# A change to a kernel

A Trainium2 kernel in Tile for eight cores. Each change is traced through the code before it is run; then its result is given, and at the end why.

## The inputs

From the reference program:

~~~python
D_MODEL = 1024
BATCH = 1
SEQ = 2048
DEPTH = 1
LRU_W = 256
LRU_BLOCKS = 4
LRU_BLOCK_W = LRU_W // LRU_BLOCKS
LRU_C = 8.0
CONV_W = 4
MLSTM_HEADS = 4
MLSTM_HEAD_DIM = 64
MLSTM_W = MLSTM_HEADS * MLSTM_HEAD_DIM
MLSTM_CHUNK = 64
SB_HEADS = 4
SB_HEAD_DIM = 64
SB_W = SB_HEADS * SB_HEAD_DIM
SB_BLOCK = 128
FF = ((8 * D_MODEL // 3 + 255) // 256) * 256
EPS = 1e-6
SPLIT_SIZES = (LRU_W, LRU_W, 2 * MLSTM_W, MLSTM_W, MLSTM_W, MLSTM_HEADS, MLSTM_HEADS,
               SB_W, SB_W, SB_W, D_MODEL, D_MODEL, D_MODEL)
IN_COLS = sum(SPLIT_SIZES)
kernel_name = "hybrid_rglru_mlstm_stickbreaking_block"
_drawn_inputs = setup_float32
def setup_float32(seed: int = 0) -> dict:
    key = jax.random.key(0)
    ks = jax.random.split(key, 24)
    f32 = jnp.float32
    D = D_MODEL
    def nrm(k, shape, fan_in):
        return jax.random.normal(k, shape, f32) * (fan_in ** -0.5)
    a0 = jax.random.uniform(ks[8], (DEPTH, LRU_W), f32, 0.9, 0.999)
    s0 = a0 ** (1.0 / LRU_C)
    lru_lambda = jnp.log(s0) - jnp.log1p(-s0)
    fg_b = (jnp.linspace(3.0, 6.0, MLSTM_HEADS, dtype=f32)[None, :]
            + 0.1 * jax.random.normal(ks[11], (DEPTH, MLSTM_HEADS), f32))
    return {
        "x": jax.random.normal(ks[0], (BATCH, SEQ, D), f32),
        "norm_mix_g": 1.0 + 0.02 * jax.random.normal(ks[1], (DEPTH, D), f32),
        "w_in": nrm(ks[2], (DEPTH, D, IN_COLS), D),
        "conv_lru_w": nrm(ks[3], (DEPTH, CONV_W, LRU_W), CONV_W),
        "lru_wa": nrm(ks[4], (DEPTH, LRU_BLOCKS, LRU_BLOCK_W, LRU_BLOCK_W), LRU_BLOCK_W),
        "lru_ba": 0.02 * jax.random.normal(ks[5], (DEPTH, LRU_W), f32),
        "lru_wx": nrm(ks[6], (DEPTH, LRU_BLOCKS, LRU_BLOCK_W, LRU_BLOCK_W), LRU_BLOCK_W),
        "lru_bx": 0.02 * jax.random.normal(ks[7], (DEPTH, LRU_W), f32),
        "lru_lambda": lru_lambda,
        "conv_mlstm_w": nrm(ks[9], (DEPTH, CONV_W, 2 * MLSTM_W), CONV_W),
        "mlstm_ig_b": 0.1 * jax.random.normal(ks[10], (DEPTH, MLSTM_HEADS), f32),
        "mlstm_fg_b": fg_b,
        "w_out_lru": nrm(ks[12], (DEPTH, LRU_W, D), LRU_W),
        "w_out_mlstm": nrm(ks[13], (DEPTH, MLSTM_W, D), MLSTM_W),
        "w_out_sb": nrm(ks[14], (DEPTH, SB_W, D), SB_W),
        "w_o": nrm(ks[15], (DEPTH, D, D), D),
        "norm_ffn_g": 1.0 + 0.02 * jax.random.normal(ks[16], (DEPTH, D), f32),
        "w_ffn_in": nrm(ks[17], (DEPTH, D, 2 * FF), D),
        "w_ffn_out": nrm(ks[18], (DEPTH, FF, D), FF),
        "final_norm_g": 1.0 + 0.02 * jax.random.normal(ks[19], (D,), f32),
    }
def setup_float32(seed=0):
    import zlib
    import numpy as np
    out = dict(_drawn_inputs(seed))
    spreads = {}
    factors = {'norm_mix_g': 4.175,
     'lru_ba': 8.0,
     'lru_bx': 8.0,
     'mlstm_ig_b': 134.801,
     'norm_ffn_g': 4.13,
     'final_norm_g': 22.714}
    for name, (base, spread) in spreads.items():
        noise = np.random.default_rng([zlib.crc32(name.encode()), seed]).standard_normal(out[name].shape)
        drawn = base * np.exp(spread * noise) if base else spread * noise
        out[name] = __import__('jax').numpy.asarray(drawn.astype(out[name].dtype))
    for name, factor in factors.items():
        out[name] = (out[name] * factor).astype(out[name].dtype)
    return out
def setup_inputs():
    return {k: jnp.asarray(v).astype(jnp.bfloat16) for k, v in setup_float32(0).items()}
~~~

## The kernel

This version passes the check below. Parts that the changes do not touch are left out, as marked.

~~~python
import ml_dtypes
import numpy as np
import concourse.bass as bass
from concourse import mybir
from concourse.kernels.custom_comms.operand import get_peer_info
from concourse.libnrt import PhysicalAddress, logical_to_physical_core_id
AF = mybir.ActivationFunctionType
ALU = mybir.AluOpType
AX = mybir.AxisListType
BF = mybir.dt.bfloat16
F32 = mybir.dt.float32
GROUPS = [list(range(8))]
NEG = -1.0e30
EPS = 1e-6
FF = 2816
def input_shard_spec():
    return {}
def _consts():
    i = np.arange(128)
    ident = np.eye(128, dtype=np.float32)
    negtri = -(i[:, None] > i[None, :]).astype(np.float32)
    negones = -np.ones((128, 128), np.float32)
# ... lines 23 to 26 left out
    for half in range(2):
        ok = i[:, None] < (64 * half + r)[None, :]
        sb.append(np.concatenate([np.where(ok, 0.0, NEG), ok.astype(np.float64)], 1))
    sb = np.stack(sb).astype(ml_dtypes.bfloat16)
    core = np.arange(8)
    pre = (core[None, :] < core[:, None]).astype(np.float32)
    sbp = np.stack([sb[c % 2] for c in range(8)])
    prep = np.broadcast_to(pre[:, None, :], (8, 128, 8)).copy()
    sel = np.zeros((128, 6 * 128 + 128), np.float32)
    for h in range(4):
# ... lines 37 to 46 left out
def kernel(tc, ins, outs):
# ... lines 48 to 59 left out
    wp = es.enter_context(tc.tile_pool(name="wp", bufs=6))
    cp = es.enter_context(tc.tile_pool(name="cp", bufs=1))
    pp = es.enter_context(tc.tile_pool(name="pp", bufs=4, space=bass.MemoryType.PSUM))
    flip = [0]
    def psum(name, tag="ps"):
        return pp.tile([128, 512], F32, tag=tag, name=name)
    def psum2(name):
        flip[0] ^= 1
        return psum(name, ("ps", "g")[flip[0]])
    kp_es = ExitStack()
    kp = kp_es.enter_context(tc.tile_pool(name="kp", bufs=1))
    sp = kp_es.enter_context(tc.tile_pool(name="sp", bufs=1))
    xp_es = ExitStack()
    xp = xp_es.enter_context(tc.tile_pool(name="xp", bufs=1))
    pid = nc.sync.partition_id()
    epst = cp.tile([128, 1], F32, name="epst")
    nc.vector.memset(epst[:], EPS)
    dum = cp.tile([128, 1], F32, name="dum")
    nc.scalar.activation(out=dum[:], in_=epst[:], func=AF.Sqrt)
    wz = cp.tile([128, 512], BF, name="wz")
    nc.vector.memset(wz[:], 0.0)
    def warm(n):
        ps = psum2("warm")
        for _ in range(n):
            nc.tensor.matmul(ps[:], lhsT=wz[:, 0:128], rhs=wz[:], start=True, stop=True)
    warm(12)
    x_sb = cp.tile([128, 2, 1024], BF, name="x_sb")
    for r in range(2):
        nc.sync.dma_start(out=x_sb[:, r, :], in_=x[0, bass.ds(pid * 256 + r * 128, 128), :])
    cb = cp.tile([128, 4, 128], BF, name="cb")
    nc.scalar.dma_start(out=cb[:], in_=cb_d[:, :].rearrange("p (a b) -> p a b", a=4))
    ident, negtri, negones, dmask = (cb[:, i, :] for i in range(4))
    g1b = sp.tile([128, 1024], BF, name="g1b", tag="e2")
    nc.sync.dma_start(out=g1b[:], in_=ins["norm_mix_g"].broadcast_to([128, 1024]))
    xhh = sp.tile([3, 2, 1024], BF, name="xhh", tag="e4")
    xh, hh = xhh[:, 0, :], xhh[:, 1, :]
    nc.sync.dma_start(out=xh, in_=x[0, bass.ds((pid * 256 + 2045) % 2048, 3), :])
    pre = cp.tile([128, 8], F32, name="pre")
    nc.sync.dma_start(out=pre[:], in_=prep_d[bass.ds(pid, 1), :, :].rearrange("o p c -> p (o c)"))
    def wtile(name):
        return wp.tile([128, 4096], BF, tag="w", name=name)
    def wload(name, c0, n=512, after=None):
        t = wtile(name)
        if after is not None:
            nc.sync.dma_start(out=t[0:1, 0:8], in_=after)
            nc.sync.dma_start(out=t[0:1, 2048:2056], in_=after)
        v = t[:, 0:8 * n].rearrange("p (k c) -> p k c", k=8)
        for q in range(2):
            nc.sync.dma_start(out=v[:, 4 * q:4 * q + 4], in_=w_in[:, 4 * q:4 * q + 4, c0:c0 + n])
        return v
# ... lines 110 to 113 left out
    prow = xp.tile([32, 128], BF, name="prow")
    nc.gpsimd.memset(prow[:], 0.0)
    def param_rows(r0, ap, n):
        nc.sync.dma_start(out=prow[r0:r0 + n, :], in_=ap)
# ... lines 118 to 122 left out
    smask = cp.tile([128, 128], BF, name="smask")
    nc.sync.dma_start(out=smask[:], in_=sbp_d[bass.ds(pid, 1), :, :].rearrange("o p c -> p (o c)"))
    wif0 = xp.tile([128, 8, 8], BF, name="wif0")
    with nc.allow_non_contiguous_dma(reason="8 gate columns"):
        nc.gpsimd.dma_start(out=wif0[:], in_=w_in[:, :, 1536:1544])
    wbd = kp.tile([128, 2, 2, 128], BF, name="wbd")
# ... lines 129 to 133 left out
    ifb = cp.tile([64, 1], BF, name="ifb")
# ... lines 135 to 138 left out
    fgb = cp.tile([128, 1024], BF, name="fgb")
    g2b = cp.tile([128, 1024], BF, name="g2b")
    zo = cp.tile([128, 2], F32, name="zo")
    nc.gpsimd.memset(zo[:, 0:1], 0.0)
    nc.gpsimd.memset(zo[:, 1:2], 1.0)
    wif = kp.tile([128, 8, 64], BF, name="wif")
    nc.gpsimd.memset(wif[:], 0.0)
    pay = kp.tile([128, 136], F32, name="pay")
    nc.gpsimd.memset(pay[:, 134:136], 0.0)
    aw = xp.tile([36, 256], F32, name="aw")
    nc.gpsimd.memset(aw[:], 0.0)
    V1 = xp.tile([128, 2, 4, 65], BF, name="V1")
    nc.gpsimd.memset(V1[:, :, :, 64:65], 1.0)
    nM3 = xp.tile([68, 256], BF, name="nM3")
    nc.gpsimd.memset(nM3[:], 0.0)
    nMr = xp.tile([4, 256], F32, name="nMr")
    nMb = xp.tile([4, 256], BF, name="nMb")
    Cb = kp.tile([128, 2, 2, 65], BF, name="Cb")
    nc.gpsimd.memset(Cb[:], 0.0)
    ar = kp.tile([68, 256], F32, name="ar")
    nc.gpsimd.memset(ar[:], 0.0)
    junk = cp.tile([128, 1024], BF, name="junk")
    def root(src, n=1):
        p = src.shape[0]
        rs = cp.tile([p, 1], F32, name="rs", tag="rs%d" % p, bufs=4)
        nc.scalar.activation(out=rs[:], in_=src, func=AF.Sqrt, scale=1.0 / 1024, bias=epst[0:p, :])
        nc.vector.reciprocal(out=rs[:], in_=rs[:])
        return rs[:]
    act_order = tc.manual_schedule(engines={mybir.EngineType.Activation})
    act_order.__enter__()
    hT = cp.tile([128, 8, 260], BF, name="hT", tag="hT")
    ss = cp.tile([128, 2], F32, name="ss")
    ssh = cp.tile([3, 1], F32, name="ssh")
    rs1 = []
    for r in range(2):
        nc.scalar.activation(out=junk[:], in_=x_sb[:, r, :], func=AF.Square, accum_out=ss[:, r:r + 1])
        rs1.append(root(ss[:, r:r + 1]))
    hx = cp.tile([128, 2, 1024], BF, name="hx")
    def norm_s(xs, rs, g, r):
        for n in range(2):
            c = slice(n * 512, n * 512 + 512)
            nc.vector.scalar_tensor_tensor(out=hx[:, r, c], in0=xs[:, c], scalar=rs, in1=g[:, c], op0=ALU.mult, op1=ALU.mult)
    def norm_T(dst, r):
        for n in range(2):
            tp = psum2("tp")[:].bitcast(BF)[:, 0:512].rearrange("p (k c) -> p k c", k=4)
            for k in range(4):
                nc.tensor.transpose(tp[:, k, :], hx[:, r, (4 * n + k) * 128:(4 * n + k + 1) * 128], ident)
            if n:
                nc.vector.tensor_copy(out=dst[:, 4 * n:4 * n + 4, :], in_=tp)
            else:
                nc.scalar.copy(dst[:, 4 * n:4 * n + 4, :], tp)
    for r in range(2):
        norm_s(x_sb[:, r, :], rs1[r], g1b, r)
        norm_T(hT[:, :, 3 + 128 * r:131 + 128 * r], r)
        warm(4)
    def projT(ps, wv, c0, m, n0, n):
        for k in range(8):
            nc.tensor.matmul(ps, lhsT=wv[:, k, c0:c0 + m], rhs=hT[:, k, n0:n0 + n], start=k == 0, stop=k == 7)
# ... lines 197 to 200 left out
    rcv = sp.tile([64, 8, 640], BF, name="rcv", tag="r10")
    snd = sp.tile([64, 8, 640], BF, name="snd", tag="t12")
    for kind in (1, 2, 0):
        for i in range(2):
            ps = psum2("kqv")
            projT(ps[:, 0:256], wsbv if kind == 2 else wsqk, i * 128 + (256 if kind == 1 else 0), 128, 3, 256)
            for hp in range(2):
# ... lines 208 to 216 left out
                else:
                    o = 0 if kind == 1 else 256
                    nc.vector.tensor_copy(out=snd[:, 2 * h, o:o + 256], in_=src)
                    nc.scalar.copy(snd[:, 2 * h + 1, o:o + 256], src)
    def exchange(dst, src, **kw):
        with tc.collective(replica_groups=GROUPS, shared_outs=[dst], sems=1) as cc:
            inc = cc.remote_dma_broadcast_einops(dst, src, remote_sem=cc.sems[0], **kw)
            cc.wait_inc(cc.sems[0], inc, acquire=[dst])
    nc.scalar.activation(out=hh, in_=hh, func=AF.Copy, scale=rsh)
    nc.gpsimd.tensor_copy(out=wif[:, :, 0:4], in_=wif0[:, :, 0:4])
    nc.gpsimd.tensor_copy(out=wif[:, :, 32:36], in_=wif0[:, :, 4:8])
# ... lines 228 to 231 left out
    sel = kp.tile([128, 896], F32, name="sel")
    nc.sync.dma_start(out=sel[:], in_=sel_d[:, :])
    idf = sel[:, 768:896]
    sel3 = kp.tile([68, 512], BF, name="sel3")
# ... lines 236 to 238 left out
    nifb = cp.tile([64, 1], F32, name="nifb")
    nc.gpsimd.tensor_scalar(out=nifb[:], in0=ifb[:], scalar1=-1.0, scalar2=None, op0=ALU.mult)
    ifbf = cp.tile([64, 1], F32, name="ifbf")
    nc.gpsimd.tensor_copy(out=ifbf[:], in_=ifb[:])
    def conv(ps, dst, w):
        nc.vector.tensor_scalar(out=dst, in0=ps[:, 0:256], scalar1=w(0), scalar2=None, op0=ALU.mult)
        for j in range(1, 4):
            nc.vector.scalar_tensor_tensor(out=dst, in0=ps[:, j:j + 256], scalar=w(j), in1=dst, op0=ALU.mult, op1=ALU.add)
    xa = xp.tile([128, 2, 256], F32, name="xa")
    xab = xp.tile([128, 2, 256], BF, name="xab")
    cath = sp.tile([128, 8, 256], F32, name="cath", tag="s8b")
    cacc, th = cath[:, 0:4, :], cath[:, 4:8, :]
    mqk = kp.tile([128, 4, 256], BF, name="mqk")
    zer, one = zo[:, 0:1].to_broadcast([128, 256]), zo[:, 1:2].to_broadcast([128, 256])
    hlcA = kp.tile([128, 4, 256], F32, name="hlcA", tag="h4")
    hl, cA = hlcA[:, 0:2, :], hlcA[:, 2:4, :]
    to = kp.tile([128, 2, 256], BF, name="to")
    nc.scalar.activation(out=dum[:], in_=epst[:], func=AF.Gelu_apprx_tanh)
    for r in range(2):
        ps = psum2("vo")
        for k in range(8):
            nc.tensor.matmul(ps[:], lhsT=hT[:, k, 3 + 128 * r:131 + 128 * r], rhs=wvov[:, k, 0:512], start=k == 0, stop=k == 7)
        nc.vector.tensor_copy(out=V1[:, r, :, 0:64], in_=ps[:, 0:256].rearrange("p (h d) -> p h d", h=4))
        nc.scalar.activation(out=to[:, r, :], in_=ps[:, 256:512], func=AF.Tanh, scale=0.5)
    tph = psum2("tph")[:].bitcast(BF)[:, 0:128]
    for k in range(8):
        nc.tensor.transpose(tph[:, 4 * k:4 * k + 3], hh[:, k * 128:(k + 1) * 128], ident[0:3, 0:3])
    nc.vector.tensor_copy(out=hT[:, :, 0:3], in_=tph[:, 0:32].rearrange("p (k c) -> p k c", k=8)[:, :, 0:3])
    tpr = psum2("tpr")[:].bitcast(BF)[:, 0:32]
    nc.tensor.transpose(tpr, prow[:], ident[0:32, 0:32])
    par = cp.tile([128, 32], F32, name="par")
    nc.vector.tensor_copy(out=par[:], in_=tpr)
    def clw(j, i):
        return par[:, 2 * j + i:2 * j + i + 1]
    cmw_t = cp.tile([128, 16], F32, name="cmw")
    nc.vector.tensor_scalar(out=cmw_t[:], in0=par[:, 8:24], scalar1=0.5, scalar2=None, op0=ALU.mult)
    def cmw(j, i):
        return cmw_t[:, 4 * j + i:4 * j + i + 1]
    hb_ = cp.tile([128, 4], F32, name="hb_")
    nc.vector.tensor_scalar(out=hb_[:], in0=par[:, 24:28], scalar1=0.5, scalar2=None, op0=ALU.mult)
    gel = kp.tile([128, 2, 256], BF, name="gel")
    ifs = xp.tile([36, 256], F32, name="ifs")
    spl = cp.tile([128, 2], F32, name="spl")
    spp = cp.tile([128, 4], F32, name="spp")
    fsp = xp.tile([4, 256], F32, name="fsp")
    den = sp.tile([128, 2, 256], F32, name="den", tag="d2", bufs=2)
    u = sp.tile([128, 2, 256], F32, name="u", tag="d2", bufs=2)
    tg = sp.tile([128, 24, 256], BF, name="tg", tag="t12")
    held = [True]
    kept = []
    def flush():
        for b, n in kept[:2]:
            kept.pop(0)
            t = tg[:, b * 8 + n:b * 8 + n + 2, :]
            nc.scalar.activation(out=t, in_=t, func=AF.Tanh, scale=0.5)
    def gate_gen():
        for b in range(3):
            for n in range(0, 8, 2):
                ps = psum("gps", "g")
                for q in range(2):
                    for k in range(8):
                        c0 = ((n + q) % 4) * 128
                        nc.tensor.matmul(ps[:, q * 256:(q + 1) * 256], lhsT=wg[2 * b + n // 4][:, k, c0:c0 + 128], rhs=hT[:, k, 3:259], start=k == 0, stop=k == 7)
                        if not (q and k == 7):
                            yield False
                dst = tg[:, b * 8 + n:b * 8 + n + 2, :].rearrange("p a b -> p (a b)")
                if held[0]:
                    kept.append((b, n))
                    nc.vector.tensor_copy(out=dst, in_=ps[:])
                else:
                    nc.scalar.activation(out=dst, in_=ps[:], func=AF.Tanh, scale=0.5)
                yield False
    def proj_gen():
# ... lines 312 to 321 left out
        nc.vector.tensor_copy(out=ifs[0:36, :], in_=psif[0:36, 0:256])
        nc.scalar.activation(out=spl[:], in_=par[:, 28:30], func=AF.Softplus, scale=-1.0)
        nc.vector.tensor_scalar(out=spp[:, 0:2], in0=spl[:], scalar1=4.0, scalar2=None, op0=ALU.mult)
        nc.vector.tensor_scalar(out=spp[:, 2:4], in0=spl[:], scalar1=-4.0, scalar2=None, op0=ALU.mult)
        nc.scalar.activation(out=fsp[:], in_=ifs[32:36, :], func=AF.Softplus, scale=-1.0, bias=nifb[32:36, :])
        for i in range(2):
            ps = psum("lrx", "g")
# ... lines 329 to 341 left out
    def fill(n):
        for _ in range(n):
            if next(gg, True):
                break
# ... lines 346 to 348 left out
    def qT(g, w):
        return rcv[:, 8 - w // 64:8, 512 + 64 * g:576 + 64 * g]
    def kT(j):
        return rcv[:, j // 2, (j % 2) * 128:(j % 2) * 128 + 128]
    def width(g, j):
        return 512 - 64 * ((j + 1) // 2 if g == 0 else j // 2)
    banks = [[], []]
    where = [{}, {}]
    for g in range(2):
# ... lines 358 to 361 left out
        for j in big:
            w = width(g, j)
            b = [(j, 0, w)]
            if w < 512:
                m = [k for k in small if width(g, k) == 512 - w][0]
                small.remove(m)
                b.append((m, w, 512 - w))
            banks[g].append(b)
        banks[g].append([(half[0], 0, 256), (half[1], 256, 256)])
        assert not small
        for bi, b in enumerate(banks[g]):
# ... lines 373 to 376 left out
    def ltri(g):
        for j in range(16):
            pass
    def lsum(g):
        eng = nc.gpsimd if g else nc.vector
        if g == 0:
            S = cp.tile([128, 8, 512], BF, name="S0", tag="s8a")
        else:
            S = sp.tile([128, 8, 512], BF, name="S1", tag="s8b")
        St[g] = [S[:, i, :] for i in range(8)] + [sp.tile([128, 512], BF, name="S8")[:]] * g
        prev = None
        for j in sorted(where[g], reverse=True):
            bi, c0, w = where[g][j]
            S = St[g][bi]
# ... lines 391 to 393 left out
            if prev:
                pb, pc, pw = prev
                eng.tensor_tensor(out=S[:, c0 + w - pw:c0 + w], in0=St[g][pb][:, pc:pc + pw], in1=Lt[g][pb][:, pc:pc + pw], op=ALU.add)
            prev = (bi, c0, w)
    for g in range(2):
        nb = len(banks[g])
        Lg = cp.tile([128, nb, 512], BF, name="L%d" % g, tag="L%d" % g)
        Ng = cp.tile([128, nb, 512], BF, name="N%d" % g, tag="N%d" % g)
        Ng_.append(Ng)
        Lt[g] = [Lg[:, i, :] for i in range(nb)]
        Nt[g] = [Ng[:, i, :] for i in range(nb)]
        for bi, bank in enumerate(banks[g]):
# ... lines 406 to 408 left out
            L, N = Lt[g][bi], Nt[g][bi]
            nc.scalar.activation(out=L, in_=zp[:], func=AF.Softplus)
            nc.scalar.activation(out=N, in_=zp[:], func=AF.Softplus, scale=-1.0)
            for j, c0, w in bank:
                if j % 2 == g:
# ... lines 414 to 419 left out
    vR = sp.tile([128, 16, 64], BF, name="vR", tag="e2")
    for hf in range(2):
# ... lines 422 to 425 left out
        nc.vector.tensor_copy(out=vR[:, hf * 8:hf * 8 + 8, :], in_=vps)
    wob = []
    t0, t1_ = wtile("wob01"), wtile("wob2")
    for b, nm in enumerate(("w_out_lru", "w_out_mlstm", "w_out_sb")):
        v = (t0, t0, t1_)[b][:, 2048 * (b % 2):2048 * (b % 2) + 2048].rearrange("p (k c) -> p k c", k=2)
        nc.sync.dma_start(out=v, in_=ins[nm][0].rearrange("(k p) c -> p k c", p=128))
        wob.append(v)
    hcs = kp.tile([128, 2, 256], BF, name="hcs")
    def sig(g, b0, b1):
        nc.scalar.activation(out=Ng_[g][:, b0:b1, :], in_=Ng_[g][:, b0:b1, :], func=AF.Exp, scale=-1.0)
        for bi in range(b0, b1):
            for j, c0, w in banks[g][bi]:
                if j % 2 == g:
                    N = Nt[g][bi][:, c0:c0 + 64]
                    nc.vector.tensor_tensor(out=N, in0=N, in1=smask[:, 64:128], op=ALU.mult)
    sos = []
    def pass2(g, hooks):
# ... lines 443 to 445 left out
        def av(A, bi):
            bank = banks[g][bi]
            for n, (j, c0, w) in enumerate(bank):
                nc.tensor.matmul(ops[0:64, 512 - w:512], lhsT=vR[:, j, :], rhs=A[:, c0:c0 + w], start=state["first"], stop=bi == 0 and n == len(bank) - 1, skip_group_check=True)
                state["first"] = False
        prev = None
        for bi in reversed(range(nb)):
# ... lines 453 to 457 left out
            A = sp.tile([128, 512], BF, name="A", tag="A", bufs=3)
# ... lines 459 to 468 left out
        so = sp.tile([64, 8, 64], BF, name="so%d" % g)
        sos.append(so)
        nc.vector.tensor_copy(out=so[:].rearrange("p a b -> p (a b)"), in_=ops[0:64, :])
        ro = sp.tile([64, 8, 64], BF, name="ro%d" % g)
        exchange(ro[:], so[:], rearrange="R p S f -> S p R f")
        return ro
    def spread(g, ro):
        rov = ro[:].rearrange("p (h f) c -> p h f c", f=2)
        for hp in range(2):
            (nc.scalar.copy if g else nc.gpsimd.tensor_copy)(out=hcs[64 * hp:64 * hp + 64, :, g * 128:(g + 1) * 128].rearrange("p i (f c) -> p i f c", f=2),
                                  in_=rov.rearrange("p (i h) f c -> p h i f c", h=2)[:, hp])
    lrub = sp.tile([128, 10, 256], F32, name="lrub", tag="r10")
# ... lines 481 to 483 left out
    def h_th():
        nc.scalar.activation(out=th, in_=cacc, func=AF.Tanh)
        nc.vector.scalar_tensor_tensor(out=mqk[:], in0=th, scalar=1.0, in1=cacc, op0=ALU.add, op1=ALU.mult)
    def h_tri():
        for wi in range(2):
            ps = psum("lgt")
            for i in range(2):
                nc.tensor.matmul(ps[:, i * 256:(i + 1) * 256], lhsT=wbd[:, wi, i, :], rhs=xab[:, i, :], start=True, stop=True)
            for i in range(2):
                nc.scalar.activation(out=tri_[:, wi, i, :], in_=ps[:, i * 256:(i + 1) * 256], func=AF.Tanh, scale=0.5, bias=hb_[:, 2 * wi + i:2 * wi + i + 1])
    def h_lt():
        for i in range(2):
            nc.scalar.activation(out=lT[:, i, :], in_=tri_[:, 0, i, :], func=AF.Tanh, scale=spp[:, i:i + 1], bias=spp[:, i:i + 1])
        for i in range(2):
            nc.scalar.activation(out=la[:, i, :], in_=tri_[:, 0, i, :], func=AF.Exp, scale=spp[:, 2 + i:3 + i], bias=spp[:, 2 + i:3 + i])
        nc.vector.tensor_tensor(out=den[:], in0=la, in1=la, op=ALU.mult)
        nc.vector.scalar_tensor_tensor(out=den[:], in0=den[:], scalar=1.0, in1=lT, op0=ALU.add, op1=ALU.mult)
        nc.vector.scalar_tensor_tensor(out=u[:], in0=tri_[:, 1], scalar=1.0, in1=xa[:], op0=ALU.add, op1=ALU.mult)
    def h_f():
        nc.vector.tensor_tensor_scan(out=Fp[:], data0=one[0:4, :], data1=fsp[:], initial=0.0, op0=ALU.mult, op1=ALU.add)
        nc.vector.scalar_tensor_tensor(out=aw[0:4, :], in0=ifs[0:4, :], scalar=ifbf[0:4, :], in1=Fp[:], op0=ALU.add, op1=ALU.add)
        nc.vector.tensor_tensor_scan(out=Ml[:], data0=zer[0:4, :], data1=aw[0:4, :], initial=NEG, op0=ALU.add, op1=ALU.max)
        nc.vector.tensor_scalar(out=nM[:], in0=Ml[:], scalar1=-1.0, scalar2=None, op0=ALU.mult)
        nc.vector.tensor_copy(out=pay[0:4, 134:135], in_=Fp[:, 255:256])
        nc.vector.tensor_copy(out=pay[0:4, 135:136], in_=Ml[:, 255:256])
    def h_split():
        nc.gpsimd.tensor_copy(out=nM3[0:4, :], in_=nM[:])
        nc.gpsimd.tensor_tensor(out=nMr[:], in0=nM[:], in1=nM3[0:4, :], op=ALU.subtract)
        nc.gpsimd.tensor_copy(out=nMb[:], in_=nMr[:])
        nc.gpsimd.tensor_copy(out=nM3[32:36, :], in_=nMb[:])
        nc.gpsimd.tensor_tensor(out=nMr[:], in0=nMr[:], in1=nMb[:], op=ALU.subtract)
        nc.gpsimd.tensor_copy(out=nM3[64:68, :], in_=nMr[:])
    def h_k():
        kps = psum("kps")[:].bitcast(BF)[:, 0:512].rearrange("p (r c) -> p r c", r=2)
        for r in range(2):
            for i in range(2):
                nc.tensor.transpose(kps[:, r, i * 128:(i + 1) * 128], mqk[:, 2 + i, r * 128:(r + 1) * 128], ident)
        nc.vector.tensor_copy(out=kR[:], in_=kps)
    def h_aw():
        nc.scalar.activation(out=aw[32:36, :], in_=aw[0:4, :], func=AF.Exp, bias=nM[:, 255:256])
        pst = psum("pst")
        for r in range(2):
            nc.tensor.transpose(pst[:, r * 64:r * 64 + 36], aw[:, r * 128:(r + 1) * 128], idf[0:36, 0:36])
        nc.vector.tensor_copy(out=awT[:], in_=pst[:, 0:128].rearrange("p (r c) -> p r c", r=2)[:, :, 0:36])
        nc.vector.tensor_tensor(out=V1w[:], in0=V1[:], in1=awT[:, :, 32:36].unsqueeze(3).to_broadcast([128, 2, 4, 65]), op=ALU.mult)
    def h_st():
        for p in range(2):
            st = psum("st")
            for r in range(2):
                nc.tensor.matmul(st[:, 0:130], lhsT=kR[:, r, p * 128:(p + 1) * 128], rhs=V1w[:, r, 2 * p:2 * p + 2, :], start=r == 0, stop=r == 1)
            for hp in range(2):
                nc.vector.tensor_copy(out=pay[64 * hp:64 * hp + 64, p * 65:(p + 1) * 65], in_=st[64 * hp:64 * hp + 64, hp * 65:(hp + 1) * 65])
    Fp = kp.tile([4, 256], F32, name="Fp")
    Ml = kp.tile([4, 256], F32, name="Ml")
    nM = xp.tile([4, 256], F32, name="nM")
    kR = xp.tile([128, 2, 256], BF, name="kR")
    awT = xp.tile([128, 2, 36], F32, name="awT")
    V1w = xp.tile([128, 2, 4, 65], BF, name="V1w")
    Pm = sp.tile([128, 4, 384], BF, name="Pm", tag="e4")
    numl = kp.tile([128, 2, 4, 65], F32, name="numl")
    gat = kp.tile([128, 8, 136], F32, name="gat")
    def h_sq():
        nc.scalar.activation(out=den[:], in_=den[:], func=AF.Sqrt, scale=0.25)
        nc.vector.tensor_tensor(out=u[:], in0=u[:], in1=den[:], op=ALU.mult)
    def lru_scan():
        for i in range(2):
            nc.vector.tensor_tensor_scan(out=hl[:, i, :], data0=la[:, i, :], data1=u[:, i, :], initial=0.0, op0=ALU.mult, op1=ALU.add)
            nc.vector.tensor_tensor_scan(out=cA[:, i, :], data0=la[:, i, :], data1=zer, initial=1.0, op0=ALU.mult, op1=ALU.add)
        nc.vector.tensor_copy(out=pay[:, 130:132], in_=cA[:, :, 255])
        nc.vector.tensor_copy(out=pay[:, 132:134], in_=hl[:, :, 255])
    def hp_(f):
        def run():
            with tc.high_priority():
                f()
        return run
    def h_ag():
        exchange(gat[:], pay[:], repeat="R p f -> S p R f")
    steps = [lambda: (h_f(), h_split(), h_tri()), h_th, lambda: (h_lt(), lsum(1)), h_k, h_aw, lambda: (h_st(), h_sq()), lru_scan, h_ag]
    ro0 = pass2(0, dict(enumerate(steps)))
    def slot(tag, name):
        if tag == "w":
            return wtile(name)[:]
        return cp.tile([128, 8 + int(tag[1]), 512], BF, tag=tag, name=name)[:, 0:8, :].rearrange("p a b -> p (a b)")
    wov = []
    for i in range(2):
        v = slot(("L0", "N0")[i], "wo%d" % i).rearrange("p (k c) -> p k c", k=8)
        nc.sync.dma_start(out=v, in_=ins["w_o"][0].rearrange("(k p) c -> p k c", p=128)[:, :, i * 512:(i + 1) * 512])
        wov.append(v)
    wfi = []
    fin = ins["w_ffn_in"][0].rearrange("(k p) (g c) -> p k g c", p=128, g=2)
    def load_wfi(tag, after=None):
        i = len(wfi)
        v = slot(tag, "wfi%d" % i).rearrange("p (k g c) -> p k g c", k=8, g=2)
        if after is not None:
            for g in range(2):
                nc.sync.dma_start(out=v[0:1, 0, g, 0:8], in_=after)
        for g in range(2):
            nc.sync.dma_start(out=v[:, :, g, :], in_=fin[:, :, g, i * 256:(i + 1) * 256])
        wfi.append(v)
    def h_D(h):
        hp, ti = 64 * (h % 2), h // 2
        dps = psum("dps")
        nc.tensor.matmul(dps[:, 0:128], lhsT=ident, rhs=dmask, start=True, stop=False, skip_group_check=True)
        nc.tensor.matmul(dps[:, 256:384], lhsT=ident, rhs=dmask, start=False, stop=False, skip_group_check=True)
        nc.tensor.matmul(dps[:, 0:256], lhsT=sel3[:, h * 128:(h + 1) * 128], rhs=nM3[:], start=False, stop=True, skip_group_check=True)
        nc.tensor.matmul(dps[:, 256:384], lhsT=sel3[:, h * 128:(h + 1) * 128], rhs=nM3[:, 128:256], start=False, stop=True, skip_group_check=True)
        Dm = sp.tile([128, 384], F32, name="Dm", tag="d2", bufs=2)
        nc.scalar.activation(out=Dm[:, 0:256], in_=dps[:, 0:256], func=AF.Exp, bias=awT[:, 0, h:h + 1])
        nc.scalar.activation(out=Dm[:, 256:384], in_=dps[:, 256:384], func=AF.Exp, bias=awT[:, 1, h:h + 1])
        sps = psum("sps")
        nc.tensor.matmul(sps[:, 0:256], lhsT=mqk[hp:hp + 64, 2 + ti, 0:128], rhs=mqk[hp:hp + 64, ti, 0:256], start=True, stop=True)
        nc.tensor.matmul(sps[:, 256:384], lhsT=mqk[hp:hp + 64, 2 + ti, 128:256], rhs=mqk[hp:hp + 64, ti, 128:256], start=True, stop=True)
        nc.vector.scalar_tensor_tensor(out=Pm[:, h, :], in0=sps[:, 0:384], scalar=0.125, in1=Dm[:], op0=ALU.mult, op1=ALU.mult)
    def h_num():
        for r in range(2):
            nps = psum("nps")
            for h in range(4):
                o = nps[:, h * 65:(h + 1) * 65]
                if r == 0:
                    nc.tensor.matmul(o, lhsT=Pm[:, h, 0:128], rhs=V1[:, 0, h, :], start=True, stop=True)
                else:
                    nc.tensor.matmul(o, lhsT=Pm[:, h, 128:256], rhs=V1[:, 0, h, :], start=True, stop=False)
                    nc.tensor.matmul(o, lhsT=Pm[:, h, 256:384], rhs=V1[:, 1, h, :], start=False, stop=True)
            nc.scalar.copy(numl[:, r].rearrange("p h d -> p (h d)"), nps[:, 0:260])
    lA = kp.tile([128, 2, 8], F32, name="lA")
    le = kp.tile([128, 2, 8], F32, name="le")
    nm8 = kp.tile([128, 8], F32, name="nm8")
    hin = kp.tile([128, 2, 8], F32, name="hin")
    ylr = kp.tile([128, 2, 256], BF, name="ylr")
    s4 = kp.tile([4, 6, 8], F32, name="s4")
    c4 = kp.tile([4, 4], F32, name="c4")
    w8 = kp.tile([4, 8], F32, name="w8")
    wB = kp.tile([128, 2, 8], F32, name="wB")
    Cin = kp.tile([128, 2, 65], F32, name="Cin")
    ctmp = sp.tile([128, 8, 65], F32, name="ctmp", tag="d2", bufs=2)
    Mg = kp.tile([4, 256], F32, name="Mg")
    ef = kp.tile([128, 2, 3, 4], F32, name="ef")
    ymb = kp.tile([128, 2, 4, 64], BF, name="ymb")
    yml = kp.tile([128, 2, 2, 128], BF, name="yml")
    gA, ge = gat[:, :, 130:132], gat[:, :, 132:134]
    m8 = pre[:]
    m8b = m8.unsqueeze(1).to_broadcast([128, 2, 8])
    gF, gM = gat[0:4, :, 134], gat[0:4, :, 135]
    m4 = pre[0:4, :]
    def h_c1():
        nc.vector.tensor_scalar(out=nm8[:], in0=m8, scalar1=-1.0, scalar2=1.0, op0=ALU.mult, op1=ALU.add)
        nc.vector.tensor_tensor(out=lA[:], in0=gA.rearrange("p c i -> p i c"), in1=m8b, op=ALU.mult)
        nc.vector.tensor_tensor(out=lA[:], in0=lA[:], in1=nm8[:].unsqueeze(1).to_broadcast([128, 2, 8]), op=ALU.add)
        nc.vector.tensor_tensor(out=le[:], in0=ge.rearrange("p c i -> p i c"), in1=m8b, op=ALU.mult)
        for i in range(2):
            nc.vector.tensor_tensor_scan(out=hin[:, i, :], data0=lA[:, i, :], data1=le[:, i, :], initial=0.0, op0=ALU.mult, op1=ALU.add)
            nc.vector.scalar_tensor_tensor(out=hl[:, i, :], in0=cA[:, i, :], scalar=hin[:, i, 7:8], in1=hl[:, i, :], op0=ALU.mult, op1=ALU.add)
        nc.gpsimd.tensor_tensor(out=ylr[:], in0=hl, in1=gel[:], op=ALU.mult)
    def h_c2():
        nc.vector.tensor_tensor(out=s4[:, 0], in0=gF, in1=m4, op=ALU.mult)
        nc.vector.tensor_tensor_scan(out=s4[:, 1], data0=zo[0:4, 1:2].to_broadcast([4, 8]), data1=s4[:, 0], initial=0.0, op0=ALU.mult, op1=ALU.add)
        nc.vector.tensor_tensor(out=s4[:, 2], in0=s4[:, 1], in1=s4[:, 0], op=ALU.subtract)
        nc.vector.tensor_tensor(out=s4[:, 2], in0=s4[:, 2], in1=gM, op=ALU.add)
        nc.vector.tensor_tensor(out=s4[:, 2], in0=s4[:, 2], in1=m4, op=ALU.mult)
        nc.vector.tensor_scalar(out=s4[:, 3], in0=m4, scalar1=-NEG, scalar2=NEG, op0=ALU.mult, op1=ALU.add)
        nc.vector.tensor_tensor(out=s4[:, 3], in0=s4[:, 2], in1=s4[:, 3], op=ALU.add)
        nc.vector.tensor_reduce(out=c4[:, 0:1], in_=s4[:, 3], axis=AX.X, op=ALU.max)
        nc.vector.tensor_scalar(out=c4[:, 0:1], in0=c4[:, 0:1], scalar1=0.0, scalar2=None, op0=ALU.max)
        nc.vector.tensor_scalar(out=c4[:, 1:2], in0=c4[:, 0:1], scalar1=-1.0, scalar2=None, op0=ALU.mult)
        nc.vector.tensor_tensor(out=c4[:, 2:3], in0=c4[:, 0:1], in1=s4[:, 1, 7:8], op=ALU.subtract)
    def h_c3():
        nc.scalar.activation(out=w8[:], in_=s4[:, 3], func=AF.Exp, bias=c4[:, 1:2])
        wps = psum2("wps")
        for p in range(2):
            nc.tensor.matmul(wps[:, p * 8:(p + 1) * 8], lhsT=sel[0:4, 512 + p * 128:512 + (p + 1) * 128], rhs=w8[:], start=True, stop=True)
        nc.vector.tensor_copy(out=wB[:], in_=wps[:, 0:16].rearrange("p (a b) -> p a b", a=2))
        h_ci(0)
    def h_ci(p):
        nc.vector.tensor_tensor(out=ctmp[:], in0=gat[:, :, p * 65:(p + 1) * 65], in1=wB[:, p].unsqueeze(2).to_broadcast([128, 8, 65]), op=ALU.mult)
        nc.vector.tensor_reduce(out=Cin[:, p, :], in_=ctmp[:].rearrange("p c e -> p e c"), axis=AX.X, op=ALU.add)
    def h_c3b():
        h_ci(1)
        for hp in range(2):
            nc.vector.tensor_copy(out=Cb[64 * hp:64 * hp + 64, :, hp, :], in_=Cin[64 * hp:64 * hp + 64, :, :])
    def h_mg():
        nc.gpsimd.tensor_scalar(out=Mg[:], in0=Ml[:], scalar1=c4[:, 2:3], scalar2=None, op0=ALU.max)
        nc.gpsimd.tensor_tensor(out=ar[0:4, :], in0=Ml[:], in1=Mg[:], op=ALU.subtract)
        nc.gpsimd.tensor_scalar(out=ar[32:36, :], in0=Mg[:], scalar1=-1.0, scalar2=c4[:, 2:3], op0=ALU.mult, op1=ALU.add)
        nc.gpsimd.tensor_tensor(out=ar[64:68, :], in0=Fp[:], in1=Mg[:], op=ALU.subtract)
    def h_c4():
        aps = psum2("aps")
        for r in range(2):
            nc.tensor.transpose(aps[:, r * 96:r * 96 + 68], ar[:, r * 128:(r + 1) * 128], idf[0:68, 0:68])
        for r in range(2):
            nc.scalar.activation(out=ef[:, r], in_=aps[:, r * 96:r * 96 + 96].rearrange("p (a b) -> p a b", b=32)[:, :, 0:4], func=AF.Exp)
    mtm = sp.tile([128, 20, 256], BF, name="mtm", tag="r10")
    mv = mtm[:].rearrange("p a c -> p (a c)").rearrange("p (z q c) -> p z q c", q=4, c=128)
    mg = kp.tile([128, 2, 8, 128], BF, name="mg", tag="h4")
    def outproj(b, r, n):
        ps = psum2("yp")
        rc = slice(r * 128, r * 128 + 128)
        for q in range(4):
            for k in range(2):
                rhs = yml[:, r, k, :] if b == 1 else (ylr, None, hcs)[b][:, k, rc]
                nc.tensor.matmul(ps[:, q * 128:(q + 1) * 128], lhsT=wob[b][:, k, (n + q) * 128:(n + q + 1) * 128], rhs=rhs, start=k == 0, stop=k == 1)
        z = (2 * r + n // 4, 4 + 2 * r + n // 4, 8 + n // 4)[b]
        def gate():
            nc.vector.scalar_tensor_tensor(out=mv[:, z], in0=tg[:, b * 8 + n:b * 8 + n + 4, rc], scalar=1.0, in1=ps[:].rearrange("p (q c) -> p q c", q=4), op0=ALU.add, op1=ALU.mult)
        return gate
    def add_c(r, n):
        z = 2 * r + n // 4
        nc.gpsimd.tensor_tensor(out=mv[:, z], in0=mv[:, z], in1=mv[:, 8 + n // 4], op=ALU.add)
    def add_b(r, n):
        z = 2 * r + n // 4
        nc.vector.tensor_tensor(out=mg[:, r, n:n + 4, :], in0=mv[:, z], in1=mv[:, 4 + z], op=ALU.add)
    def yml_T(r):
        yps = psum2("yps")[:].bitcast(BF)[:, 0:256].rearrange("p (i c) -> p i c", i=2)
        for i in range(2):
            nc.tensor.transpose(yps[:, i, :], ymb[:, r, 2 * i:2 * i + 2, :].rearrange("p h d -> p (h d)"), ident)
        nc.scalar.copy(yml[:, r], yps)
    def h_y(r):
        ips = psum2("ips")
        for ti in range(2):
            nc.tensor.matmul(ips[:, ti * 130:(ti + 1) * 130], lhsT=mqk[:, ti, r * 128:(r + 1) * 128], rhs=Cb[:, ti].rearrange("p a b -> p (a b)"), start=True, stop=True)
        t1 = kp.tile([128, 4, 65], F32, name="t1", tag="t1", bufs=1)
        t2 = kp.tile([128, 4, 65], F32, name="t2", tag="t2", bufs=1)
        dn = kp.tile([128, 4], F32, name="dn", tag="dn", bufs=2)
        nc.gpsimd.tensor_tensor(out=t1[:], in0=numl[:, r], in1=ef[:, r, 0].unsqueeze(2).to_broadcast([128, 4, 65]), op=ALU.mult)
        return [
            lambda: nc.vector.scalar_tensor_tensor(out=t2[:], in0=ips[:, 0:260].rearrange("p (h d) -> p h d", h=4), scalar=0.125, in1=ef[:, r, 1].unsqueeze(2).to_broadcast([128, 4, 65]), op0=ALU.mult, op1=ALU.mult),
            lambda: nc.vector.tensor_tensor(out=t1[:], in0=t1[:], in1=t2[:], op=ALU.add),
            lambda: nc.vector.scalar_tensor_tensor(out=dn[:], in0=t1[:, :, 64], scalar=-1.0, in1=t1[:, :, 64], op0=ALU.mult, op1=ALU.max),
            lambda: nc.vector.tensor_tensor(out=dn[:], in0=dn[:], in1=ef[:, r, 2], op=ALU.max),
            lambda: nc.vector.reciprocal(out=dn[:], in_=dn[:]),
            lambda: nc.vector.scalar_tensor_tensor(out=t2[:, :, 0:64], in0=t1[:, :, 0:64], scalar=0.5, in1=dn[:].unsqueeze(2).to_broadcast([128, 4, 64]), op0=ALU.mult, op1=ALU.mult),
            lambda: nc.vector.scalar_tensor_tensor(out=ymb[:, r], in0=to[:, r].rearrange("p (h d) -> p h d", h=4), scalar=1.0, in1=t2[:, :, 0:64], op0=ALU.add, op1=ALU.mult),
        ]
    dve_order = tc.manual_schedule(engines={mybir.EngineType.DVE})
    dve_order.__enter__()
    ro1 = pass2(1, {0: lambda: h_D(0), 1: lambda: (h_c2(), h_D(1)), 2: lambda: h_D(2), 3: lambda: (h_c3(), h_mg(), h_D(3)), 4: lambda: (h_c3b(), h_num()), 5: lambda: (h_c4(), h_c1(), flush()),
                    6: lambda: ([f() for f in h_y(0)], flush()), 7: flush, 8: flush})
    pe_order = tc.manual_schedule(engines={mybir.EngineType.PE})
    pe_order.__enter__()
    hy = h_y(1)
    spread(0, ro0)
    hy[0]()
    outproj(0, 0, 0)()
    hy[1]()
    fill(8)
    yml_T(0)
    outproj(2, 0, 0)()
    hy[2]()
    add_c(0, 0)
    outproj(0, 0, 4)()
    hy[3]()
    fill(400)
    outproj(1, 0, 0)()
    hy[4]()
    outproj(2, 0, 4)()
    hy[5]()
    add_c(0, 4)
    outproj(1, 0, 4)()
    hy[6]()
    for n in (0, 4):
        add_b(0, n)
    outproj(0, 1, 0)()
    spread(1, ro1)
    yml_T(1)
    for i, t in enumerate(("w", "w", "w", "w", "L1", "N1")):
        load_wfi(t, sos[1][0:1, 7, 56:64] if i in (1, 2, 3, 4) else None)
    outproj(2, 1, 0)()
    add_c(1, 0)
    outproj(0, 1, 4)()
    outproj(2, 1, 4)()
    add_c(1, 4)
    outproj(1, 1, 0)()
    outproj(1, 1, 4)()
    for n in (0, 4):
        add_b(1, n)
    pss = [[], []]
    for r in range(2):
        for n in range(2):
            ps = psum2("wops")
            for k in range(8):
                nc.tensor.matmul(ps[:], lhsT=mg[:, r, k, :], rhs=wov[n][:, k, :], start=k == 0, stop=k == 7)
            pss[r].append(ps)
    pe_order.__exit__(None, None, None)
    dve_order.__exit__(None, None, None)
    act_order.__exit__(None, None, None)
    fp_es = ExitStack()
    x1 = cp.tile([128, 2, 1024], F32, name="x1", tag="s8a")
    hfT = cp.tile([128, 8, 260], BF, name="hfT", tag="hT")
    def add_norm(r, pss, scale, base, name):
        sq = cp.tile([128, 2], F32, name=name, tag="sq", bufs=4)
        for n in range(2):
            c = slice(n * 512, n * 512 + 512)
            nc.vector.scalar_tensor_tensor(out=x1[:, r, c], in0=pss[n][:], scalar=scale, in1=base[:, c], op0=ALU.mult, op1=ALU.add)
            nc.scalar.activation(out=junk[:, c], in_=x1[:, r, c], func=AF.Square, accum_out=sq[:, n:n + 1])
        xgs = []
        for n in range(2):
            c = slice(n * 512, n * 512 + 512)
            xgs.append(sp.tile([128, 512], F32, name="xg2", tag="d2", bufs=2)[:])
            nc.vector.tensor_tensor(out=xgs[n], in0=x1[:, r, c], in1=g2b[:, c], op=ALU.mult)
        nc.vector.tensor_tensor(out=sq[:, 0:1], in0=sq[:, 0:1], in1=sq[:, 1:2], op=ALU.add)
        return root(sq[:, 0:1]), xgs
    nc.scalar.activation(out=dum[:], in_=tg[:, 23, 0:1], func=AF.Sqrt, scale=0.0, bias=epst[:])
    for r in range(2):
        rs2, xgs = add_norm(r, pss[r], 0.5, x_sb[:, r, :], "s2")
        if r == 1:
            norm_T(hfT[:, :, 0:128], 0)
        for n in range(2):
            nc.vector.tensor_scalar(out=hx[:, r, n * 512:n * 512 + 512], in0=xgs[n], scalar1=rs2, scalar2=None, op0=ALU.mult)
    for t in ("w", "w", "L0", "N0", "w"):
        load_wfi(t)
    wfo = []
    fo = ins["w_ffn_out"][0].rearrange("(k p) c -> p k c", p=128)
    for i, t in enumerate(("w", "w", "w", "L1", "N1", "w")):
        n = 4 if i < 5 else 2
        v = slot(t, "wfo%d" % i)[:, 0:n * 1024].rearrange("p (k c) -> p k c", k=n)
        for q in range(n // 2):
            nc.sync.dma_start(out=v[:, 2 * q:2 * q + 2], in_=fo[:, i * 4 + 2 * q:i * 4 + 2 * q + 2, :])
        wfo.append(v)
    early = {}
    def ffi(ps, f, c):
        wv, c0 = wfi[f // 2], (f % 2) * 128
        w = c.stop - c.start
        for g in range(2):
            for k in range(8):
                nc.tensor.matmul(ps[:, g * 256 + c.start:g * 256 + c.stop], lhsT=wv[:, k, g, c0:c0 + 128], rhs=hfT[:, k, c], start=k == 0, stop=k == 7)
    for f in range(4):
        early[f] = psum2("ffi")
        ffi(early[f], f, slice(0, 128))
    norm_T(hfT[:, :, 128:256], 1)
    xp_es.close()
    kp_es.close()
    fp = es.enter_context(tc.tile_pool(name="fp", bufs=1, reuse_waits="tile"))
    act = fp.tile([128, 22, 256], BF, name="act")
    for f in range(22):
        if f in early:
            ps = early[f]
            ffi(ps, f, slice(128, 256))
        else:
            ps = psum2("ffi")
            ffi(ps, f, slice(0, 256))
        sg = fp.tile([128, 256], BF, name="sg", tag="sg", bufs=3)
        nc.scalar.activation(out=sg[:], in_=ps[:, 0:256], func=AF.Silu)
        nc.vector.tensor_tensor(out=act[:, f, :], in0=sg[:], in1=ps[:, 256:512], op=ALU.mult)
    nc.scalar.activation(out=dum[:], in_=act[:, 21, 0:1], func=AF.Sqrt, scale=0.0, bias=epst[:])
    ob = fp.tile([128, 2, 1024], BF, name="ob")
    al = [fp.tile([128, 7, 1024], BF, name="al%d" % r) for r in range(2)]
    for r in range(2):
        nc.gpsimd.tensor_copy(out=al[r][0:1, 0, 0:1], in_=act[0:1, 4 + 6 * r, 0:1])
        nc.gpsimd.memset(al[r][:], 0.0)
    cc = es.enter_context(tc.collective(replica_groups=GROUPS, shared_outs=[al[0][:], al[1][:]], sems=4))
    def send(r, n):
        c = slice(n * 512, n * 512 + 512)
        for arm in tc.SwitchCoreId([mybir.EngineType.Pool]):
            me = arm.logical % 8
            def pa(rank):
                return PhysicalAddress.from_phys(logical_to_physical_core_id(arm.logical - me + rank, arm.node_id_4), node_id=arm.node_id_4)
            if me:
                to0 = get_peer_info(arm.pa, pa(0))
                cc.remote_dma(al[r][:, me - 1, c], ob[:, r, c], remote_sem=cc.sems[2 * r + n], pid=to0.peer_pid, routing_id=to0.peer_routing_id, dma_engine_mask=to0.peer_dma_mask)
            else:
                cc.wait_entry_barrier(synchronizes=[])
                cc.wait_inc(cc.sems[2 * r + n], sum(bin(get_peer_info(pa(k), arm.pa).peer_dma_mask).count("1") for k in range(1, 8)), acquire=[al[r][:, :, c]])
    orow = out[0].rearrange("(R r p) d -> r p R d", R=8, r=2)
    pieces = [[(0, 0, 512), (1, 0, 512)], [(0, 0, 512), (1, 0, 256), (1, 256, 256)]]
    for r in range(2):
        pss = [psum2("fo%d" % n) for n in range(len(pieces[r]))]
        sq = cp.tile([128, 4], F32, name="s3", tag="sq4", bufs=2)
        for q, (n, o, w) in enumerate(pieces[r]):
            for k in range(22):
                nc.tensor.matmul(pss[q][:, o:o + w], lhsT=act[:, k, r * 128:(r + 1) * 128], rhs=wfo[k // 4][:, k % 4, n * 512 + o:n * 512 + o + w], start=k == 0, stop=k == 21)
            c = slice(n * 512 + o, n * 512 + o + w)
            nc.vector.tensor_tensor(out=x1[:, r, c], in0=pss[q][:, o:o + w], in1=x1[:, r, c], op=ALU.add)
            nc.scalar.activation(out=junk[:, c], in_=x1[:, r, c], func=AF.Square, accum_out=sq[:, q:q + 1])
        nq = len(pieces[r])
        nc.vector.tensor_reduce(out=sq[:, 3:4], in_=sq[:, 0:nq], axis=AX.X, op=ALU.add)
        for q, (n, o, w) in enumerate(pieces[r]):
            c = slice(n * 512 + o, n * 512 + o + w)
            nc.vector.tensor_tensor(out=x1[:, r, c], in0=x1[:, r, c], in1=fgb[:, c], op=ALU.mult)
        rs3 = root(sq[:, 3:4])
        for n in range(2):
            c = slice(n * 512, n * 512 + 512)
            if n:
                nc.scalar.activation(out=ob[:, r, c], in_=x1[:, r, c], func=AF.Copy, scale=rs3)
            else:
                nc.vector.tensor_scalar(out=ob[:, r, c], in0=x1[:, r, c], scalar1=rs3, scalar2=None, op0=ALU.mult)
        for n in range(2):
            send(r, n)
        with tc.If(pid == 0):
            nc.sync.dma_start(out=orow[r][:, 0, :], in_=ob[:, r, :])
            for n in range(2):
                c = slice(n * 512, n * 512 + 512)
                nc.sync.dma_start(out=orow[r][:, 1:8, c], in_=al[r][:, :, c])
    es.close()
~~~

## The check

Each version is built for the chip and then run in the instruction-level simulator with its race detector on. The run must end, and the outputs must be finite and agree with the reference within bounds. A version can fail by a data race, a semaphore race, a deadlock, NaN or inf, wrong values, a read of memory that it has not written, or a refusal by the build. The simulator fills memory that was never written with NaN and refuses most reads of bytes that still belong to an earlier tile. Tile gives a tile its slot at its first write; tiles of one tag take their slots in the order in which the code first writes them, while other ready work may be reordered; a deadlock over slots is found when the kernel is built.

## Change 1, to the kernel above

~~~diff
--- before.py
+++ after.py
@@ -685,6 +685,15 @@
         def gate():
             nc.vector.scalar_tensor_tensor(out=mv[:, z], in0=tg[:, b * 8 + n:b * 8 + n + 4, rc], scalar=1.0, in1=ps[:].rearrange("p (q c) -> p q c", q=4), op0=ALU.add, op1=ALU.mult)
         return gate
+    def early_a(n):
+        ps = psum2("yp")
+        rc = slice(128, 256)
+        for q in range(4):
+            for k in range(2):
+                nc.tensor.matmul(ps[:, q * 128:(q + 1) * 128], lhsT=wob[0][:, k, (n + q) * 128:(n + q + 1) * 128], rhs=ylr[:, k, rc], start=k == 0, stop=k == 1)
+        y = mv[:, 6 + n // 4]
+        nc.scalar.copy(y, ps[:].rearrange("p (q c) -> p q c", q=4))
+        nc.gpsimd.scalar_tensor_tensor(out=mv[:, 2 + n // 4], in0=tg[:, n:n + 4, rc], scalar=1.0, in1=y, op0=ALU.add, op1=ALU.mult)
     def add_c(r, n):
         z = 2 * r + n // 4
         nc.gpsimd.tensor_tensor(out=mv[:, z], in0=mv[:, z], in1=mv[:, 8 + n // 4], op=ALU.add)
@@ -723,9 +732,11 @@
     spread(0, ro0)
     hy[0]()
     outproj(0, 0, 0)()
+    early_a(0)
     hy[1]()
     fill(8)
     yml_T(0)
+    early_a(4)
     outproj(2, 0, 0)()
     hy[2]()
     add_c(0, 0)
@@ -741,27 +752,28 @@
     hy[6]()
     for n in (0, 4):
         add_b(0, n)
-    outproj(0, 1, 0)()
     spread(1, ro1)
-    yml_T(1)
+    pss = [[None] * 2, [None] * 2]
+    def w_o(r, n):
+        pss[r][n] = psum2("wops")
+        for k in range(8):
+            nc.tensor.matmul(pss[r][n][:], lhsT=mg[:, r, k, :], rhs=wov[n][:, k, :], start=k == 0, stop=k == 7)
     for i, t in enumerate(("w", "w", "w", "w", "L1", "N1")):
         load_wfi(t, sos[1][0:1, 7, 56:64] if i in (1, 2, 3, 4) else None)
     outproj(2, 1, 0)()
     add_c(1, 0)
-    outproj(0, 1, 4)()
     outproj(2, 1, 4)()
     add_c(1, 4)
+    yml_T(1)
+    nc.scalar.activation(out=dum[:], in_=tg[:, 23, 0:1], func=AF.Sqrt, scale=0.0, bias=epst[:])
+    w_o(0, 0)
     outproj(1, 1, 0)()
     outproj(1, 1, 4)()
+    w_o(0, 1)
     for n in (0, 4):
         add_b(1, n)
-    pss = [[], []]
-    for r in range(2):
-        for n in range(2):
-            ps = psum2("wops")
-            for k in range(8):
-                nc.tensor.matmul(ps[:], lhsT=mg[:, r, k, :], rhs=wov[n][:, k, :], start=k == 0, stop=k == 7)
-            pss[r].append(ps)
+    for n in range(2):
+        w_o(1, n)
     pe_order.__exit__(None, None, None)
     dve_order.__exit__(None, None, None)
     act_order.__exit__(None, None, None)
@@ -781,7 +793,6 @@
             nc.vector.tensor_tensor(out=xgs[n], in0=x1[:, r, c], in1=g2b[:, c], op=ALU.mult)
         nc.vector.tensor_tensor(out=sq[:, 0:1], in0=sq[:, 0:1], in1=sq[:, 1:2], op=ALU.add)
         return root(sq[:, 0:1]), xgs
-    nc.scalar.activation(out=dum[:], in_=tg[:, 23, 0:1], func=AF.Sqrt, scale=0.0, bias=epst[:])
     for r in range(2):
         rs2, xgs = add_norm(r, pss[r], 0.5, x_sb[:, r, :], "s2")
         if r == 1:
~~~

### Trace

1. The diff, hunk by hunk.
 - Hunk 1 adds `early_a(n)`: one `psum2("yp")` bank, eight matmuls from `wob[0]` and `ylr[:, k, 128:256]`, a ScalarE copy into `mv[:, 6 + n // 4]`, and a GpSimd `scalar_tensor_tensor` into `mv[:, 2 + n // 4]`.
 - Hunk 2 calls `early_a(0)` after `outproj(0, 0, 0)()` and `early_a(4)` after `yml_T(0)`.
 - Hunk 3 removes `outproj(0, 1, 0)()` and `outproj(0, 1, 4)()`, moves `yml_T(1)` after `add_c(1, 4)`, moves in the dummy Sqrt that writes `dum`, and replaces the w_o loop by `w_o(r, n)` with two calls placed earlier.
 - Hunk 4 removes the Sqrt from its old place.

2. Shapes and slots of `mv`. `mtm` holds 20*256 = 5120 bf16 per partition, and one z covers 4*128 = 512, so z runs 0..9. `early_a(0)` uses y = 6 and out = 2; `early_a(4)` uses y = 7 and out = 3. The removed calls had `z = 2 * r + n // 4` with r = 1, which gives 2 and 3, so the results land where they did. All of `y`, `tg[:, n:n+4, rc]` and the rearranged `ps` are [128, 4, 128]. The arithmetic is (tg + 1) * y as before, with one additional bf16 rounding of y, which is small beside the bf16 result that was already written.

3. Do the borrowed rows 6 and 7 collide with their owners? The owner is `outproj(1, 1, n)`: z = 4 + 2 + n//4 = 6, 7. It is coded after both `early_a` calls, so its VectorE write is a write-after-read against the GpSimd read of `y`, on the same tile, and Tile orders it. `add_b(1, n)` reads `mv[:, z]` and `mv[:, 4 + z]`, which are 2, 6 and 3, 7, both after `outproj(1, 1, 4)()`. Row 6 then holds the b = 1 product and not y.

4. Is `ylr` ready? It is written whole by `nc.gpsimd.tensor_tensor(out=ylr[:], in0=hl, in1=gel[:], op=ALU.mult)` in `h_c1`, hook 5 of `pass2(1, ...)`. That covers columns 128:256, and it precedes `early_a(0)` in the code.

5. Are the gates `tg[:, 0:4]` and `tg[:, 4:8]` final? `gate_gen` goes b = 0, 1, 2, each with n = 0, 2, 4, 6. `outproj(2, 0, 0)()` reads `tg[16:20]` after `fill(8)` and before `fill(400)`, so b = 0 was produced earlier. Held pieces are tanh'ed by `flush`, at most two per call, which hooks 5, 6, 7 and 8 call. How `held` is cleared lies in left-out lines. Old `outproj(0, 0, 0)()` reads the same rows 0:4 directly before `early_a(0)`. For rows 4:8, old `outproj(0, 0, 4)()` came after the same `fill(8)` with no further fill between, so `early_a(4)` sees the same writers.

6. First write of `mtm`. Tag "r10" has one slot, used by `rcv`, `lrub`, `mtm`. The ScalarE copy to row 6 could be ready near the VectorE gate to row 0; either one is held until `lrub` is released. The users of `lrub` visible in the code are the step-hook functions of `pass2(0)`, all earlier. No engine that has to finish them stands behind an `early_a` instruction.

7. Legality on the engines. GpSimd operands are `tg`, `mv[6]`, `mv[2]`, all SBUF bf16; the PSUM read is on ScalarE, as the Trainium skill's PSUM page demands, since it gives GpSimd no PSUM access. The scalar is the immediate 1.0. Elsewhere the printed code gives GpSimd `tensor_tensor` and two-op `tensor_scalar`, and `scalar_tensor_tensor` appears only on VectorE. The Trainium skill does not say that GpSimd refuses this form. This stays an open risk of a build refusal, with no printed line for it.

8. PSUM slots with the PE in manual order. Tags "ps" and "g" have four banks each and `psum2` alternates. Between `fill(8)` and `fill(400)` there are `yml_T(0)`, `early_a(4)`, `outproj(2,0,0)`, `outproj(0,0,4)`: four tiles, two per tag. A half-finished `gps` adds one to "g", making three of four, so the rotation does not wait for `gps` before `fill(400)` completes it. `ips` of `h_y(1)` is drained by `hy[0]()` ahead of `early_a(0)`. Does the ScalarE copy close a cycle? It waits for PE matmuls whose inputs, `wob[0]` and the `ylr` of step 4, come earlier, and for the slot of step 6, so its bank is freed.

9. The longer-held wops banks. From `w_o(0,0)` the tags alternate A, B, A, B, A, B over w00, o110, o114, w01, w10, w11. Tag A holds w00, o114, w10; tag B holds o110, w01, w11. The `outproj` tiles are drained by VectorE gates inside `dve_order`, and the wops tiles only in `add_norm` after it. Three tiles per tag fit in four, so no PE instruction waits for an `add_norm` read that itself sits behind it. The next tiles, `tp` of `norm_T(…, 0)`, take the fourth slot of each tag; the following ones find w00 and o110 drained.

10. Inputs of the early `w_o`. `w_o(0, n)` reads `mg[:, 0, 0:8, :]`, written by `add_b(0, 0)` and `add_b(0, 4)` above it. `w_o(1, n)` comes after `add_b(1, n)`. `mg` shares "h4" with `hlcA`, whose last reads are in `h_c1`. `pss[r][n]` is filled for all four pairs before `add_norm` indexes it.

11. Moved `yml_T(1)` and Sqrt. `ymb[:, 1]` comes from `hy[6]()`, earlier; the consumers `outproj(1, 1, 0)` and `(1, 1, 4)` are still later. `spread(1, ro1)` still precedes `outproj(2, 1, 0)`. The Sqrt reads `tg[:, 23, 0:1]`, written by `fill(400)`, and writes scratch `dum`. ScalarE work placed after it is Square and Sqrt; a table load is a matter of time anyway.

12. The GpSimd chain. `add_c(1, 0)` reads `mv[2]` from `early_a(0)` on the same partitions and `mv[8]` from VectorE. The page on GpSimd warns only about partitions another core wrote, and the tile dependency is tracked in any case. `outproj(2, 1, 0)` overwrites `mv[8]` after `add_c(0, 0)` read it, tracked likewise. The new GpSimd work does not feed the send of `exchange(ro[:], so[:], ...)` in `pass2(1)`.

13. Weights. `wob[0]` is last read earlier than before, and `wob[1]` and `wob[2]` are still read after `load_wfi`, as previously, with the four "w" loads relying on the gate weights that `fill(400)` finishes. No wait is turned around.

14. Weighing: no fault was found. The riskiest new access is the ScalarE write of y into rows 6 and 7, closed by the later `outproj(1, 1, n)` write in code order to the same tile. The residual doubt is step 7, a refusal of the GpSimd instruction. The forecast is a pass.

Verdict before the run: it passes the check (chance of passing: 73 in 100).

### Result

The version was refused by the build.

~~~text
ValueError: I-1345: Engine Pool is invalid for TensorScalarPtr instruction. Must be DVE. A scalar_tensor_tensor runs only on the Vector engine (DVE), and the compiler refuses the program. Use nc.vector.scalar_tensor_tensor
~~~

## Trying a fix

Step 7 named this refusal as its open risk: the TensorScalarPtr refused on Pool is the only printed `nc.gpsimd.scalar_tensor_tensor`, the last line of `early_a`. Splitting it into `tensor_scalar` and `tensor_tensor`, forms already printed on GpSimd, keeps the gate product off VectorE, as the change intended.

~~~diff
--- before.py
+++ after.py
@@ -694,5 +694,7 @@
         y = mv[:, 6 + n // 4]
         nc.scalar.copy(y, ps[:].rearrange("p (q c) -> p q c", q=4))
-        nc.gpsimd.scalar_tensor_tensor(out=mv[:, 2 + n // 4], in0=tg[:, n:n + 4, rc], scalar=1.0, in1=y, op0=ALU.add, op1=ALU.mult)
+        a = mv[:, 2 + n // 4]
+        nc.gpsimd.tensor_scalar(out=a, in0=tg[:, n:n + 4, rc], scalar1=1.0, scalar2=None, op0=ALU.add)
+        nc.gpsimd.tensor_tensor(out=a, in0=a, in1=y, op=ALU.mult)
     def add_c(r, n):
         z = 2 * r + n // 4
~~~

Both instruction forms already stand on GpSimd in code that builds, and the pair computes (tg + 1) * y in rows 2 and 3, with no new tile. Storing tg + 1 in bf16 adds one rounding, small beside those already present. The in-place product follows its own write on the same partitions, and the tile dependency is tracked. What remains is a fault in the reordered PSUM or manual engine orders that the refusal hid; steps 8 and 9 speak against it. Chance of passing: 82 in 100.

The patched version passed the check.

The run confirms that the two-instruction form on GpSimd builds and that the result stays within bounds; the patched version was not run on a chip. The patch cures the fault and adds no ordering beyond what the gate product needs. It gives up the single fused instruction: GpSimd now does two per call, with tg + 1 rounded to bf16 in between. That rounding is of the same relative size as each bf16 rounding already present, not small beside them as the try says; the check's bounds still hold. The copy through rows 6 and 7 and the reordering stay.

## Why change 1 failed

The rule that decides the case is that `scalar_tensor_tensor` belongs to the Vector engine alone; it comes from the message. Operand shapes, memories and the immediate scalar have no part in it. Before the change these products were made by `gate()` in `outproj`, which issues the instruction on `nc.vector`, so the rule was kept there.

On a chip. The build refuses this version, so no program exists and nothing reaches a chip.

The trace in hindsight. Step 7 reached the right line and saw the telling pattern, that `scalar_tensor_tensor` "appears only on VectorE". It left the matter as an "open risk of a build refusal", and step 14 reduced it to a "residual doubt" under "no fault was found". The forecast of a pass thus took the form as legal although no printed line used it on GpSimd. The printed GpSimd lines, apart from a `dma_start`, use `tensor_copy`, `tensor_tensor`, `tensor_scalar` and `memset`, and `h_split` and `h_mg` build their arithmetic from those forms. That was strong evidence, though not proof, and it called for a lower chance than 73.

Step 9 holds: the six tiles w00, o110, o114, w01, w10, w11 put three on each tag. Step 11 is incomplete where it says that the ScalarE work after the moved Sqrt is Square and Sqrt: `norm_T` also puts `nc.scalar.copy` there, and the Silu lines follow. This had no part in the refusal. The patched version keeps that order and the `mv` rows of steps 2 and 3, so they were no obstacle to the check.

To carry over. When an edit moves an operation from `nc.vector` to `nc.gpsimd`, check that this very instruction form is allowed on Pool; `scalar_tensor_tensor` is refused there, while `tensor_tensor` and `tensor_scalar` stand on GpSimd in the patched version, which passed.
